# A change to a kernel

A Trainium2 kernel in Tile for eight cores. Each change is traced through the code before it is run; then its result is given, and at the end why.

## The inputs

From the reference program:

~~~python
D_MODEL = 1024
BATCH = 1
SEQ = 256
DEPTH = 2
CTX_LEN = 256
GRID_W = 64
N_DIFF_HEADS = 4
DIFF_HEAD_DIM = 64
DIFF_V_DIM = 2 * DIFF_HEAD_DIM
DIFF_WIDTH = N_DIFF_HEADS * DIFF_V_DIM
ROPE_FREQS = DIFF_HEAD_DIM // 4
ROPE_THETA = 10000.0
Q_BLOCK = 128
POOL_WINDOWS = (2, 4, 8, 16)
N_POOL_GROUPS = len(POOL_WINDOWS)
POOL_GROUP_DIM = D_MODEL // 8
POOL_WIDTH = N_POOL_GROUPS * POOL_GROUP_DIM
MIX_WIDTH = DIFF_WIDTH + POOL_WIDTH
MIX_IN_WIDTH = 3 * DIFF_WIDTH + POOL_WIDTH
CONV_WIDTH = 31
CONV_CH = D_MODEL
D_FF = 2816
N_MOD = 9
N_EVEN = (DEPTH + 1) // 2
N_ODD = DEPTH // 2
ALPHA = (2.0 * DEPTH) ** 0.25
BETA = (8.0 * DEPTH) ** -0.25
FFN_HALF = 0.5
LN_EPS = 1e-5
kernel_name = 'hybrid_diffattn_pool_conformer_dit'
_first_inputs = setup_float32
~~~

The reference program's inputs, by name, type and shape, before any split over the cores:

~~~text
x: bfloat16 [1, 256, 1024]
c: bfloat16 [1, 1024]
ctx: bfloat16 [1, 256, 1024]
c_ctx: bfloat16 [1024]
w_ada: bfloat16 [2, 1024, 9216]
b_ada: bfloat16 [2, 9216]
ln_g: bfloat16 [2, 3, 1024]
ln_b: bfloat16 [2, 3, 1024]
w_ffn_in: bfloat16 [2, 2, 1024, 5632]
w_ffn_out: bfloat16 [2, 2, 2816, 1024]
w_mix_in: bfloat16 [1, 1024, 2048]
w_mix_out: bfloat16 [1, 1024, 1024]
lam_q1: bfloat16 [1, 64]
lam_k1: bfloat16 [1, 64]
lam_q2: bfloat16 [1, 64]
lam_k2: bfloat16 [1, 64]
subln_g: bfloat16 [1, 128]
w_pool: bfloat16 [1, 4, 128, 128]
pool_scale: bfloat16 [1, 512]
w_c1: bfloat16 [1, 1024, 2048]
b_c1: bfloat16 [1, 2048]
w_dw: bfloat16 [1, 31, 1024]
b_dw: bfloat16 [1, 1024]
conv_ln_g: bfloat16 [1, 1024]
conv_ln_b: bfloat16 [1, 1024]
w_c2: bfloat16 [1, 1024, 1024]
b_c2: bfloat16 [1, 1024]
~~~

## The kernel

This version passes the check below. Parts that the changes do not touch are left out, as marked.

~~~python
import math
from contextlib import ExitStack
import ml_dtypes
import numpy as np
import concourse.bass as bass
from concourse import mybir
F32 = mybir.dt.float32
I32 = mybir.dt.int32
BF = mybir.dt.bfloat16
ALU = mybir.AluOpType
AF = mybir.ActivationFunctionType
AX = mybir.AxisListType
G8 = [list(range(8))]
ALPHA = math.sqrt(2.0)
EPS = 1e-5
LAM0 = 0.8 - 0.6
RM, RB, RC = 1594946432.0, -2.2533779, 2.28256796
def input_shard_spec():
    return {"w_ffn_out": (None, None, ("core_a", "core_b", "hbm"), None)}
def _rope_tables():
    t = np.arange(256)
    pos = np.stack([t // 64, t % 64]).astype(np.float32)
    inv = (np.float32(10000.0) ** (-np.arange(16, dtype=np.float32) / np.float32(16))).astype(np.float32)
    p = np.arange(128)
    axis, pair, f = (p // 32) % 2, (p // 16) % 2, p % 16
    ang = pos[axis] * inv[f][:, None]
    rot = np.zeros((128, 128), np.float32)
    src = np.where(pair == 0, p + 16, p - 16)
    rot[src, p] = np.where(pair == 0, -1.0, 1.0)
    return np.cos(ang).astype(np.float32), np.sin(ang).astype(np.float32), rot
def _pool_bands():
    out = np.zeros((8, 2, 128, 128), np.float32)
    for r in range(8):
        win, half = (2, 4, 8, 16)[r % 4], r // 4
        for c in range(128):
            pos = half * 128 + c
            lo, hi = max(pos - win // 2, 0), min(pos - win // 2 + win, 256)
            col = np.zeros(256, np.float32)
            col[lo:hi] = 1.0 / (hi - lo)
            col[pos] -= 1.0
            out[r, :, :, c] = col.reshape(2, 128)
    return out
def kernel(tc, ins, outs):
# ... lines 44 to 51 left out
    ET = mybir.EngineType
    with ExitStack() as es:
# ... lines 54 to 56 left out
        py = es.enter_context(tc.psum_pool(name="py", bufs=2))
        pz = es.enter_context(tc.psum_pool(name="pz", bufs=2))
        pst = es.enter_context(tc.psum_pool(name="pst", bufs=1))
        def T(shape, dt, name):
            return sb.tile(shape, dt, name=name)
        def PS(shape, dt=F32, name="mm"):
            return pm.tile(shape, dt, name=name, tag="mm")
        def bc(ap, n):
            return ap.unsqueeze(2).to_broadcast([ap.shape[0], ap.shape[1], n])
        def bk(ap, k):
            return ap.unsqueeze(1).to_broadcast([ap.shape[0], k, ap.shape[1]])
        def mrg(ap):
            return ap.rearrange("p k c t -> p k (c t)")
        V, A, PE = nc.vector, nc.scalar, nc.tensor
        m0 = T([128, 16, 2], F32, "m0")
        m1a = T([128, 24, 2], F32, "m1a")
        m1b = T([128, 32, 2], F32, "m1b")
        m2 = T([128, 72, 2], F32, "m2")
        evs = [[T([128, 9, 4, 16], BF, f"ev{i}_{h}") for h in range(2)] for i in range(4)]
        a2as = [[T([128, 8, 4, 16], BF, f"a2a{i}_{h}") for h in range(2)] for i in range(4)]
        rsr = [T([128, 8, 16], F32, f"rsr{i}") for i in range(4)]
        mixr = T([128, 8, 2, 16], BF, "mixr")
        convr = T([128, 8, 2, 16], BF, "convr")
        outr = [[T([128, 256], BF, f"outr{i}_{q}") for q in range(4)] for i in range(2)]
        cc = es.enter_context(tc.collective(
            replica_groups=G8,
            shared_outs=[t[:] for t in [m0, m1a, m1b, m2, mixr, convr] + rsr + sum(outr + evs + a2as, [])],
            sems=64))
        es.enter_context(tc.manual_schedule(engines={ET.PE, ET.SP, ET.DVE, ET.Activation, ET.Pool}))
        nsem = [0]
        def sem():
            nsem[0] += 1
            return cc.sems[nsem[0] - 1]
        def allgather(dst, src, pat):
            s = sem()
            inc = cc.remote_dma_broadcast_einops(dst, src, remote_sem=s, repeat=pat)
            cc.wait_inc(s, inc, acquire=[dst])
        def alltoall(dst, src, pat):
            s = sem()
            inc = cc.remote_dma_broadcast_einops(dst, src, remote_sem=s, rearrange=pat)
            cc.wait_inc(s, inc, acquire=[dst])
        def ek(i, k):
            return evs[i][k // 4][:, 0:8, k % 4, :]
        def ekx(i, k):
            return evs[i][k // 4][:, :, k % 4, :]
        def put_shift(i, b):
            for h in range(2):
                V.tensor_copy(out=evs[i][h][:, 8], in_=bc(b[:, 4 * h:4 * h + 4], 16))
# ... lines 105 to 118 left out
        adA = wk.tile([128, 8, 1152], BF, name="adA", tag="ada", bufs=1)
        ad0, ad1a, ad1b = adA[:, :, 0:256], adA[:, :, 256:640], adA[:, :, 640:1152]
        xcs = wk.tile([128, 2, 2, 1024], BF, name="xcs", tag="big8", bufs=1)
        xs, cs = xcs[:, 0], xcs[:, 1]
        ada, ba = ins["w_ada"], ins["b_ada"]
        def ada_src(l, off, n):
            return ada[l].rearrange("(k p) n -> p k n", p=128)[:, :, bass.ds(pid * n + off, n)]
        def dma(out, in_, after=None):
            d = nc.sync.dma_start(out=out, in_=in_)
            if after is not None:
                tc.add_manual_dep(d.ins, after.ins.name,
                                  mybir.DependencyInfo(mybir.DependencyClass.Sync, mybir.DependencyReason.DATA),
                                  reason="release this group of loads")
            return d
        dma(xs[:, 0], ins["x"][0, 0:128, :])
        for kk in range(0, 8, 4):
            dma(ad0[:, kk:kk + 4, :], ada_src(0, 0, 256)[:, kk:kk + 4])
        def ba_rows(st, r, l, off, n):
            dma(st[r:r + n, :], ba[l, bass.ds(pid * n * 128 + off, n * 128)].rearrange("(r f) -> r f", f=128))
# ... lines 138 to 140 left out
        class Ffn:
            def __init__(self, l, i):
                self.w1 = wk.tile([128, 8, 2, 352], BF, name="w1", tag="w1", bufs=3)
                self.w2 = wk.tile([128, 3, 1024], BF, name="w2", tag="w2", bufs=3)
                self.src = ins["w_ffn_in"][l, i].rearrange("(k p) (g n) -> p k g n", p=128, g=2)[:, :, :, bass.ds(pid * 352, 352)]
                self.so = ins["w_ffn_out"][l, i]
            def load1(self, kk, g, after=None):
                dma(self.w1[:, kk:kk + 4, g, :], self.src[:, kk:kk + 4, g, :], after)
            def load2(self, after=None):
                dma(self.w2[:, 0:2, :], self.so[0:256, :].rearrange("(j p) n -> p j n", p=128), after)
                dma(self.w2[0:96, 2, :], self.so[256:352, :])
            def load(self, after=None):
                for i, (kk, g) in enumerate(((0, 0), (4, 0), (0, 1), (4, 1))):
                    self.load1(kk, g, after if i == 0 else None)
                self.load2()
        W = [Ffn(0, 0)]
# ... lines 157 to 164 left out
        V.memset(junk[:], 0.0)
        def warm(n):
            ps = PS([128, 512])
            for _ in range(n):
                PE.matmul(ps[:], lhsT=junk[:, 0:128], rhs=junk[:], start=True, stop=True)
        def rsqrt(rs, v, tmp):
            y, h = tmp
            V.tensor_scalar(out=y.bitcast(I32), in0=v.bitcast(I32), scalar1=-0.5, scalar2=RM, op0=ALU.mult, op1=ALU.add)
            yield
            V.tensor_tensor(out=h, in0=y, in1=y, op=ALU.mult)
            yield
            V.tensor_tensor(out=h, in0=h, in1=v, op=ALU.mult)
            yield
            yield V.scalar_tensor_tensor(out=h, in0=h, scalar=RB, in1=h, op0=ALU.add, op1=ALU.mult)
            Norm.rs_op[0] = V.scalar_tensor_tensor(out=rs, in0=h, scalar=RC, in1=y, op0=ALU.add, op1=ALU.mult)
# ... lines 180 to 189 left out
        class ModVec:
            def __init__(self, adw, ntile, bias, dst, pool=None):
                self.adw, self.n, self.bias, self.dst = adw, ntile, bias, dst
                self.ps = (pool or pm).tile([128, ntile, 2], F32, name="mod", tag="z" if pool else "mm")
            def mm(self, lo, hi):
                for t in range(lo, hi):
                    for k in range(8):
                        PE.matmul(self.ps[:, t, :], lhsT=self.adw[:, k, t * 128:(t + 1) * 128], rhs=silc[:, :, k],
                                  start=(k == 0), stop=(k == 7))
            def send(self):
                loc = wk.tile([128, self.n, 2], F32, name="mloc", tag=f"mloc{self.n}", bufs=1)
                r = V.tensor_tensor(out=loc[:], in0=self.ps[:], in1=bc(self.bias, 2), op=ALU.add)
                allgather(self.dst[:].rearrange("p (r t) s -> p r t s", r=8), loc[:], "R p t s -> S p R t s")
                return r
        def modvec(adw, ntile, bias, dst):
            mod = ModVec(adw, ntile, bias, dst)
            mod.mm(0, ntile)
            return mod.send()
        s0 = T([128, 8, 2], F32, "s0")
        def to_T(src, a, hi=None, lo=None):
            ps = [pool.tile([128, 4, 128], BF, name="xT", tag=tag) for pool, tag in (lo or (pm, "mm"), hi or (py, "y"))]
            for k in range(8):
                PE.transpose(ps[k // 4][:, k % 4, :], src[:, a, k * 128:(k + 1) * 128], ident)
            return ps
        def mod_in(xt, s):
            hm = wk.tile([128, 8, 128], BF, name="hm", tag="hm", bufs=4)
            for k in range(4):
                V.tensor_scalar(out=hm[:, k, :], in0=xt[0][:, k, :], scalar1=s0[:, k, s:s + 1], scalar2=m0[:, k, s:s + 1],
                                op0=ALU.mult, op1=ALU.add)
            for k in range(4, 8):
                A.activation(hm[:, k, :], xt[1][:, k - 4, :], AF.Identity, bias=m0[:, k, s:s + 1], scale=s0[:, k, s:s + 1])
            return hm
        def own_resid(xt, name, hs=(0, 1), h=None):
            if h is None:
                h = T([128, 8, 16], F32, name)
            for i in hs:
                V.tensor_scalar(out=h[:, 4 * i:4 * i + 4], in0=xt[i][:, :, bass.ds(pidv * 16, 16)], scalar1=ALPHA, scalar2=None, op0=ALU.mult)
            return h
        gt = T([128, 5, 8], F32, "gt")
        def gate(idx, src_ap, mul):
            V.tensor_scalar(out=gt[:, idx, :], in0=src_ap, scalar1=mul, scalar2=None, op0=ALU.mult)
            return gt[:, idx, :]
        class Chunk:
            def __init__(self, rhs, w, recv, rs=None, shift=False):
                self.rhs, self.w, self.recv, self.rs, self.shift = rhs, w, recv, rs, shift
            def g_mm(self, j, gu, ks=range(8)):
                m = 96 if j == 2 else 128
                if j == 0 and gu == 0 and 0 in ks:
                    self.a = wk.tile([128, 3, 128], BF, name="act", tag="act")
                    self.ps = {}
                if gu == 0 and 0 in ks:
                    self.ps[j] = PS([128, 2, 144 if self.shift else 128])
                for k in ks:
                    PE.matmul(self.ps[j][0:m, gu, :], lhsT=self.w.w1[:, k, gu, j * 128:j * 128 + m], rhs=self.rhs(k),
                              start=(gu == 0 and k == 0), stop=(k == 7), skip_group_check=True)
            def silu(self, j):
                m = 96 if j == 2 else 128
                if j == 0:
                    self.sl, self.sc = {}, {}
                self.sl[j] = wk.tile([128, 128], F32, name="sl", tag="sl", bufs=3)
                if self.rs is None:
                    A.activation(self.sl[j][0:m, :], self.ps[j][0:m, 0, :], AF.Silu)
                    return
                if self.shift:
                    if j == 0:
                        self.w.bias = wk.tile([128, 3, 2], F32, name="bw", tag="bw")
                    V.tensor_copy(out=self.w.bias[0:m, j, :], in_=self.ps[j][0:m, :, 128])
                self.sc[j] = wk.tile([128, 2, 128], F32, name="sc", tag="sc", bufs=3)
                V.tensor_tensor(out=self.sc[j][0:m], in0=self.ps[j][0:m, :, 0:128], in1=bk(self.rs[0:m], 2), op=ALU.mult)
                A.activation(self.sl[j][0:m, :], self.sc[j][0:m, 0, :], AF.Silu, bias=self.w.bias[0:m, j, 0:1])
            def mul(self, j):
                m = 96 if j == 2 else 128
                if self.rs is None:
                    V.tensor_tensor(out=self.a[0:m, j, :], in0=self.sl[j][0:m, :], in1=self.ps[j][0:m, 1, :], op=ALU.mult)
                else:
                    V.scalar_tensor_tensor(out=self.a[0:m, j, :], in0=self.sc[j][0:m, 1, :], scalar=self.w.bias[0:m, j, 1:2],
                                           in1=self.sl[j][0:m, :], op0=ALU.add, op1=ALU.mult)
            def mm1x(self, j):
                for ks in (range(4), range(4, 8)):
                    for gu in range(2):
                        self.g_mm(j, gu, ks)
            def mm1(self, j, mul=True):
                self.mm1x(j)
                self.silu(j)
                if mul:
                    self.mul(j)
            def mm2(self, js, ds=range(8)):
                if 0 in js and 0 in ds:
                    self.ys = [py.tile([128, 4, 128], F32, name="y", tag="y") for _ in range(2)]
                for j in js:
                    for d in ds:
                        m = 96 if j == 2 else 128
                        self.end = PE.matmul(self.ys[d // 4][:, d % 4, :], lhsT=self.w.w2[0:m, j, d * 128:(d + 1) * 128], rhs=self.a[0:m, j, :],
                                             start=(j == 0 and d % 4 == 0), stop=(j == 2), skip_group_check=True)
            def send(self, mid=None):
                s = sem()
                inc = 0
                for hh in range(2):
                    if hh == 1 and mid is not None:
                        mid()
                    part = wk.tile([128, 8, 4, 16], BF, name="part", tag=f"part{hh}")
                    self.sent = A.copy(out=part[:], in_=self.ys[hh][:].rearrange("p k (s t) -> p s k t", s=8))
                    inc += cc.remote_dma_broadcast_einops(self.recv[hh][:], part[:], remote_sem=s, rearrange="R p S k t -> S p R k t")
                cc.wait_inc(s, inc, acquire=[t[:] for t in self.recv])
            def fold_mm(self):
                self.zt = pz.tile([128, 8, 16], F32, name="z", tag="z")
                for h in range(2):
                    for r in range(8):
                        PE.matmul(self.zt[:, 4 * h:4 * h + 4, :].rearrange("p k t -> p (k t)"), lhsT=ident,
                                  rhs=self.recv[h][:, r].rearrange("p k t -> p (k t)"), start=(r == 0), stop=(r == 7))
            def fold_vec(self, g, hres, hook=None):
                self.ln = Norm(self.zt[:], 16, g, hres, hook)
        class Norm:
            rs_op = [None]
            def __init__(self, y, n, g=None, hres=None, hook=None):
                self.n = n
                self.zbq = wk.tile([128, 8, 2, n], BF, name="zbq", tag=f"zbq{n}")
# ... lines 307 to 312 left out
                t = wk.tile([128, 8, n], F32, name="zt", tag=f"zt{n}")
                z = wk.tile([128, 8, n], F32, name="zs", tag=f"zs{n}")
# ... lines 315 to 321 left out
            def stats(self):
                n = self.n
                self.st = pst.tile([128, 2, n], F32, name="st", tag="st")
                for k in range(8):
                    PE.matmul(self.st[:].rearrange("p i t -> p (i t)"), lhsT=ones[:], rhs=self.zbq[:, k].rearrange("p i t -> p (i t)"),
                              start=(k == 0), stop=(k == 7))
            def center(self):
                n = self.n
                q = wk.tile([128, 4, n], F32, name="nq", tag=f"nq{n}", bufs=4)
                self.q = [q[:, i, :] for i in range(4)]
                self.rs = self.q[1]
                self.zc = wk.tile([128, 8, n], F32, name="zc", tag=f"zc{n}", bufs=4 if n == 16 else 1)
            def mu(self):
                V.tensor_copy(out=self.q[3], in_=self.st[:, 0, :])
            def mu2(self):
                V.tensor_tensor(out=self.q[2], in0=self.q[3], in1=self.q[3], op=ALU.mult)
            def var(self):
                V.scalar_tensor_tensor(out=self.q[0], in0=self.st[:, 1, :], scalar=EPS, in1=self.q[2], op0=ALU.add, op1=ALU.subtract)
            def sub(self):
                V.tensor_tensor(out=self.zc[:], in0=self.z, in1=bk(self.st[:, 0, :], 8), op=ALU.subtract)
            def norm(self, g, hooks=()):
                hooks = dict(hooks)
                self.last = hooks.pop(4, None)
                n = self.n
                self.center()
                self.zg = wk.tile([128, 8, n], F32, name="zg", tag=f"zg{n}", bufs=2 if n == 16 else 1)
                self.mu()
                self.sub()
                self.mu2()
                self.var()
                for i, _ in enumerate(rsqrt(self.rs, self.q[0], self.q[2:4])):
                    if i == 1:
                        V.tensor_tensor(out=self.zg[:], in0=self.zc[:], in1=bc(g, n), op=ALU.mult)
                    if i in hooks:
                        hooks[i]()
            def out(self, o, b, then=(None, None)):
                hs = (slice(0, 4), slice(4, 8))
                for h in hs:
                    V.tensor_tensor(out=self.zg[:, h], in0=self.zg[:, h], in1=bk(self.rs, 4), op=ALU.mult)
                if self.last is not None:
                    self.last()
                for h, f in zip(hs, then):
                    self.done = V.tensor_tensor(out=o[:, h], in0=self.zg[:, h], in1=bc(b[:, h], self.n), op=ALU.add)
                    if f is not None:
                        f()
            def again(self, o, g, b, eng):
                n = self.n
                eng.tensor_tensor(out=self.zc[:], in0=self.zc[:], in1=bc(g, n), op=ALU.mult)
                eng.tensor_tensor(out=self.zc[:], in0=self.zc[:], in1=bk(self.rs, 8), op=ALU.mult)
                eng.tensor_tensor(out=o, in0=self.zc[:], in1=bc(b, n), op=ALU.add)
            def send_early(self, gb, ev, rsd, hook=None):
                hm = wk.tile([128, 8, self.n], BF, name="hmo", tag=f"hmo{self.n}")
                self.center()
                gain = lambda h: V.tensor_tensor(out=hm[:, 4 * h:4 * h + 4], in0=self.zc[:, 4 * h:4 * h + 4], in1=bc(gb[0][:, 4 * h:4 * h + 4], self.n), op=ALU.mult)
                self.sub()
                self.mu()
                for h, f in enumerate((self.mu2, self.var)):
                    gain(h)
                    allgather(ev[h][:, 0:8], hm[:, 4 * h:4 * h + 4], "R p k t -> S p R k t")
                    if h == 0 and hook is not None:
                        hook()
                    f()
                for _ in rsqrt(self.rs, self.q[0], self.q[2:4]):
                    pass
                self.done = self.rs_op[0]
                return lambda: allgather(rsd[:], self.rs, "R p t -> S p R t")
            def send(self, gb, ev, hooks=()):
                hm = wk.tile([128, 8, self.n], BF, name="hmo", tag=f"hmo{self.n}")
                self.norm(gb[0][:], hooks)
                self.out(hm[:], gb[1][:], [
                    lambda h=h: allgather(ev[h][:, 0:8], hm[:, 4 * h:4 * h + 4, :], "R p k t -> S p R k t") for h in range(2)])
        nv = [0]
        def vec8():
            nv[0] += 1
            return T([128, 8], F32, f"v8_{nv[0]}")
# ... lines 397 to 400 left out
        V.tensor_copy(out=vG[:], in_=psG[:, 0:5])
        loc = modvec(ad0, 2, vG[:, 0:2], m0)
        xt.append(to_T(xs, 1, lo=(pz, "z")))
        warm(3)
        W[0].load1(0, 1, loc)
        W[0].load1(4, 1)
# ... lines 407 to 410 left out
        for kk in range(0, 8, 4):
# ... lines 412 to 436 left out
        def mod_affine(li, shift, scale):
            g, b = vec8(), vec8()
            V.scalar_tensor_tensor(out=g[:], in0=scale, scalar=1.0, in1=lng[:, li * 8:li * 8 + 8], op0=ALU.add, op1=ALU.mult)
            V.scalar_tensor_tensor(out=b[:], in0=scale, scalar=1.0, in1=lnb[:, li * 8:li * 8 + 8], op0=ALU.add, op1=ALU.mult)
            V.tensor_tensor(out=b[:], in0=b[:], in1=shift, op=ALU.add)
            return g, b
        vA = T([128, 128], F32, "vA")
        lng, lnb = vA[:, 18:66], vA[:, 66:114]
        lnA = T([128, 2, 48], F32, "lnA")
        def resid(out, ln, li, eng=V):
            ln.again(out, lnA[:, 0, li * 8:li * 8 + 8], lnA[:, 1, li * 8:li * 8 + 8], eng)
        def slot(cur, prev, g, hres, gb, ev, early=(), nwarm=0):
            for j in range(2):
                cur.mm1(j, j == 0)
                if len(early) > j:
                    early[j]()
            prev.fold_mm()
            prev.fold_vec(g() if callable(g) else g, hres, lambda: cur.mul(1))
            if xct:
                own_resid(xct.pop(), None, (1,), hc[-1])
            cur.mm1(2, False)
            prev.ln.stats()
            prev.ln.send(gb() if callable(gb) else gb, ev, {0: lambda: cur.mul(2)})
            cur.mm2((0, 1))
            cur.mm2((2,))
            cur.send()
            if nwarm:
                warm(nwarm)
        def rslot(cur, prev=None, g=None, hres=None, then=None, ln=None, stats=True):
            cur.mm1x(0)
            if ln is not None and stats:
                ln.stats()
            cur.mm1x(1)
            def silus():
                cur.silu(0)
                cur.silu(1)
            if ln is not None:
                then(ln, silus)()
            else:
                silus()
            if prev is None:
                cur.mul(0)
                cur.mm1(2, False)
                cur.mul(1)
                cur.mul(2)
                for j in range(3):
                    cur.mm2((j,))
                cur.send()
                return
            prev.fold_mm()
            prev.fold_vec(g, hres, lambda: cur.mul(0))
            cur.mul(1)
            cur.mm1x(2)
            cur.mm2((0,), range(4))
            prev.ln.stats()
            cur.silu(2)
            mid = then(prev.ln, lambda: cur.mul(2))
            cur.mm2((0,), range(4, 8))
            cur.mm2((1,))
            cur.mm2((2,))
            cur.send(mid)
        mv = {}
        vH = T([128, 13], F32, "vH")
        def mod00():
            mv["loc"] = modvec(ad1a, 3, vG[:, 2:5], m1a)
            psA = PS([128, 128], BF)
            PE.transpose(psA[:], stA[:], ident)
            V.tensor_copy(out=vA[:], in_=psA[:])
            psH = PS([128, 32], BF)
            PE.transpose(psH[:], stH[:], ident[0:32, 0:32])
            V.tensor_copy(out=vH[:], in_=psH[:, 0:13])
        def mod0():
            mv["g0l"] = gate(0, m1a[:, 0:8, 0], 0.5)
            mv["g0c"] = gate(1, m1a[:, 0:8, 1], 0.5)
        hmc, hc, xct = [], [], []
        flat = T([128, 4, 8, 128], BF, "flat")
        def flatten(ev, i):
            for h in range(2):
                V.tensor_copy(out=flat[:, i, 4 * h:4 * h + 4].rearrange("p k (r t) -> p k r t", r=8), in_=ev[h][:, 0:8].rearrange("p r k t -> p k r t"))
        def ctx_in(a, hi):
            t = to_T(cs, a, hi)
            hmc.append(mod_in(t, 1))
            hc.append(own_resid(t, f"hc{a}", (0,)))
            xct.append(t)
        h1 = T([128, 8, 2, 16], F32, "h1")
        def first():
            mod00()
            for kk in range(0, 8, 4):
                dma(ad1b[:, kk:kk + 4, :], ada_src(0, 5120, 512)[:, kk:kk + 4], mv["loc"] if kk == 0 else None)
            dma(wmi[:, :, 1, :], srcm[:, :, 1, :])
            dma(wmi[:, :, 0, :], srcm[:, :, 0, :])
            ctx_in(0, (pz, "z"))
        def gbl0():
            mv["gbl"] = mod_affine(0, m1a[:, 8:16, 0], m1a[:, 16:24, 0])
            return mv["gbl"]
# ... lines 532 to 549 left out
        ctxB = Chunk(lambda k: hmc[1][:, k, :], W[0], a2as[3])
        slot(ctxA, latB, g0l, hl[1][:], gbl, evs[1],
             early=(lambda: ctx_in(1, (pz, "z")),))
        W.append(Ffn(0, 1))
        W[1].load1(0, 0, ctxA.sent)
        for kk, gu in ((4, 0), (0, 1), (4, 1)):
            W[1].load1(kk, gu)
        modvec(ad1b, 4, vH[:, 0:4], m1b)
        slot(ctxB, ctxA, g0c, hc[0][:], gbc, evs[2])
        psB = PS([128, 64], BF)
        PE.transpose(psB[:], stB[0:64, :], ident[0:64, 0:64])
        vB = T([128, 64], F32, "vB")
        V.tensor_copy(out=vB[:], in_=psB[:])
        dwt = wk.tile([128, 31, 128], BF, name="dwt", tag="big8", bufs=1)
        def dwt_part(lo, hi):
            for t in range(lo, hi):
                nc.gpsimd.tensor_scalar(out=dwt[:, t, :], in0=ident, scalar1=vB[:, 16 + t:17 + t], scalar2=None, op0=ALU.mult)
        dwt_part(0, 9)
        wmo = wk.tile([128, 8, 1024], BF, name="wmo", tag="wsq", bufs=1)
        srco = ins["w_mix_out"][0].rearrange("(k p) n -> p k n", p=128)
        for kk in (0, 2):
            dma(wmo[:, kk:kk + 2], srco[:, kk:kk + 2], ctxB.sent if kk == 0 else None)
        def lam1(lame):
            nlam = T([128, 1], F32, "nlam")
            V.scalar_tensor_tensor(out=nlam[:], in0=lame[:, 1:2], scalar=-LAM0, in1=lame[:, 0:1], op0=ALU.add, op1=ALU.subtract)
            return nlam
        def proj(out, g, ev):
            for k in range(8):
                i = PE.matmul(out, lhsT=wmi[:, k, g, :], rhs=ek(ev, k), start=(k == 0), stop=(k == 7))
            return i
        qT = T([128, 128], BF, "qT")
# ... lines 581 to 583 left out
        psq = pz.tile([128, 2, 128], F32, name="psq", tag="z")
        rcol = T([128, 1], F32, "rcol")
        bv = T([128, 128], F32, "bv")
        def lat_k(a):
            pk = PS([128, 128])
            proj(pk[:], 1, a)
            raw = wk.tile([128, 128], BF, name="raw", tag="raw")
            A.copy(out=raw[:], in_=pk[:])
            t1 = wk.tile([128, 128], F32, name="rt1", tag="rt1")
            return raw, t1, pk
        def rope_cos(t1, pk, a):
            V.tensor_tensor(out=t1[:], in0=pk[:], in1=rope[:, 0, a * 128:(a + 1) * 128], op=ALU.mult)
        def rotate(raw):
            pr = PS([128, 128])
            PE.matmul(pr[:], lhsT=mats[:, 1, :], rhs=raw[:], start=True, stop=True)
            return pr
        def rope_sin(pr, sin):
            t2 = wk.tile([128, 128], F32, name="rt2", tag="rt2")
            V.tensor_tensor(out=t2[:], in0=pr[:], in1=sin, op=ALU.mult)
            return t2
        def rope_add(out, t1, t2):
            V.tensor_tensor(out=out, in0=t1[:], in1=t2[:], op=ALU.add)
        def lat_vu(a):
            pv = PS([128, 256])
            for k in range(8):
                i = PE.matmul(pv[:], lhsT=flat[:, a, k, :], rhs=wmi[:, k, 2:4, :].rearrange("p g n -> p (g n)"),
                              start=(k == 0), stop=(k == 7))
            A.copy(out=vs[:, a, :], in_=pv[:, 0:128])
            A.copy(out=us[:, a, :], in_=pv[:, 128:256])
            return i
        def ctx_k(a):
            pk = PS([128, 128])
            i = proj(pk[:], 1, a)
            A.copy(out=kT[:, a, :], in_=pk[:])
            return i
        def ctx_v3():
            pv = pz.tile([128, 128], F32, name="pv3", tag="z")
            for k in range(8):
                PE.matmul(pv[:], lhsT=flat[:, 3, k, :], rhs=wmi[:, k, 2, :], start=(k == 0), stop=(k == 7))
            V.scalar_tensor_tensor(out=vs[:, 3, :], in0=pv[:], scalar=rcol[:], in1=bv[:], op0=ALU.mult, op1=ALU.add)
        def ctx_k3():
            pk = PS([128, 144])
            for k in range(8):
                PE.matmul(pk[:], lhsT=wmi[:, k, 1, :], rhs=ekx(3, k), start=(k == 0), stop=(k == 7))
            bk3 = T([128, 1], F32, "bk3")
            V.tensor_copy(out=bk3[:], in_=pk[:, 128:129])
            kr = T([128, 128], F32, "kr")
            V.tensor_tensor(out=kr[:], in0=pk[:, 0:128], in1=rs3, op=ALU.mult)
            V.tensor_scalar(out=kT[:, 3, :], in0=kr[:], scalar1=bk3[:], scalar2=None, op0=ALU.add)
        def ctx_v(a):
            pv = pz.tile([128, 128], F32, name="pv2", tag="z")
            for k in range(8):
                PE.matmul(pv[:], lhsT=flat[:, a, k, :], rhs=wmi[:, k, 2, :], start=(k == 0), stop=(k == 7))
            (A.copy if a == 2 else V.tensor_copy)(out=vs[:, a, :], in_=pv[:])
        ad2 = wk.tile([128, 8, 1152], BF, name="ad2", tag="ada", bufs=1)
# ... lines 639 to 662 left out
        qraw = wk.tile([128, 128], BF, name="raw", tag="qraw")
        t1q = wk.tile([128, 128], F32, name="rt1", tag="rt1q")
        ctxB.fold_vec(g0c, hc[1][:])
        V.tensor_copy(out=qraw[:], in_=qsrc)
        V.tensor_tensor(out=t1q[:], in0=qsrc, in1=rope[:, 0, bass.ds(half * 128, 128)], op=ALU.mult)
        ctxB.ln.stats()
        A.preload_act_table_set("natural_log_exp_and_others")
        lame = T([128, 2], F32, "lame")
# ... lines 671 to 678 left out
        put_shift(3, gbc[1])
        ctxB.ln.send_early(gbc, evs[3], rsr[3])()
        rs3 = rsr[3][:].rearrange("p r t -> p (r t)")
        dwt_part(9, 22)
        for kk in (4, 6):
            dma(wmo[:, kk:kk + 2], srco[:, kk:kk + 2], ctxB.ln.done if kk == 4 else None)
        def ada2(c0, c1):
            return ada_src(1, 0, 1152)[:, :, c0:c1]
        for c0, c1 in ((0, 256), (256, 704)):
            dma(ad2[:, :, c0:c1], ada2(c0, c1))
        dma(ad2[:, 0:4, 704:1152], ada2(704, 1152)[:, 0:4])
        W.append(Ffn(1, 0))
        rope_add(qT[:], t1q, rope_sin(pr, rope[:, 1, bass.ds(half * 128, 128)]))
        sc = [py.tile([128, 4, 128], F32, name="sc", tag="y") for _ in range(2)]
        sm = T([128, 14], F32, "sm")
        pex = T([128, 2, 512], BF, "pex")
        for h in range(2):
            A.copy(out=flat[:, 3, 4 * h:4 * h + 4].rearrange("p k (r t) -> p k r t", r=8), in_=evs[3][h][:, 0:8].rearrange("p r k t -> p k r t"))
        ctx_k3()
        ctx_v(2)
# ... lines 699 to 721 left out
        po = [pz.tile([128, 128], F32, name="po", tag="z") for _ in range(2)]
# ... lines 723 to 744 left out
        on = T([128, 128], BF, "on")
        V.tensor_scalar(out=on[:], in0=o1[:], scalar1=rr[:, 2:3], scalar2=1.0 - LAM0, op0=ALU.mult, op1=ALU.mult)
        pot = PS([128, 128], BF)
        PE.transpose(pot[:], on[:], ident)
        mk = V.tensor_scalar(out=mixs[:, :, 0, :], in0=pot[:].rearrange("p (s t) -> p s t", s=8),
                        scalar1=vA[:, 122:123], scalar2=None, op0=ALU.mult)
        alltoall(mixr[:], mixs[:], "R p S c t -> S p R c t")
        W[1].load2(mk)
        dma(ad2[:, 4:8, 704:1152], ada2(704, 1152)[:, 4:8])
        gb = mod_affine(1, m1b[:, 8:16, 0], m1b[:, 16:24, 0])
        g2 = gate(2, m1b[:, 24:32, 0], 0.5)
        put_shift(0, gb[1])
        mod2 = ModVec(ad2, 9, vH[:, 4:13], m2, pz)
        mod2.mm(0, 5)
        dwt_part(22, 31)
        def square_mm(w, rhs, g5, hres, gb, pair, nwarm):
            lns = []
            def mm(out, r, ds):
                for d in ds:
                    for k in range(8):
                        PE.matmul(out[:, d, :], lhsT=w[:, k, d * 128:(d + 1) * 128], rhs=r(k), start=(k == 0), stop=(k == 7))
            def norm(a, ps):
                lns.append(Norm(ps, 16, g5, hres[:, :, a, :]))
            def send(a):
                (nwarm[a] if callable(nwarm[a]) else lambda: warm(nwarm[a]))()
                lns[a].send_early(gb, evs[pair + a], rsr[pair + a])()
            if rhs(0, None) is not None:
                ps = pz.tile([128, 8, 32], F32, name="ysq", tag="z")
                mm(ps, lambda k: rhs(k, None), range(8))
                warm(3)
                for a in range(2):
                    norm(a, ps[:, :, 16 * a:16 * a + 16])
                lns[0].stats()
                send(0)
                lns[1].stats()
                mod2.mm(5, 9)
            else:
                pss = [pz.tile([128, 8, n], F32, name="ysq", tag="z") for n in (16, 32)]
                mm(pss[0], lambda k: rhs(k, 0), range(8))
                mm(pss[1], lambda k: rhs(k, 2), range(6))
                norm(0, pss[0][:])
                lns[0].stats()
                mm(pss[1], lambda k: rhs(k, 2), range(6, 8))
                send(0)
                norm(1, pss[1][:, :, 16:32])
            return lns
        mixv = mixr[:].rearrange("p (c h) x t -> p h x c t", c=2)
        h2 = T([128, 8, 2, 16], F32, "h2")
        for i in range(2):
            V.tensor_scalar(out=lnA[:, i, :], in0=vA[:, 18 + 48 * i:66 + 48 * i], scalar1=ALPHA, scalar2=None, op0=ALU.mult)
        for a, c in enumerate((latA, latB)):
            resid(h1[:, :, a, :], c.ln, 0)
        lnm = square_mm(wmo, lambda k, a: mixv[:, k % 4, k // 4], m1b[:, 0:8, 0], h1, gb, 0, (3,))
        def chunks(w, pair, recv):
            return [Chunk(lambda k, a=a: (ek if a else ekx)(pair + a, k), w, a2as[recv + a], rsr[pair + a][:].rearrange("p r t -> p (r t)"), a == 0)
                    for a in range(2)]
        def early(gb, i):
            return lambda ln, hook: ln.send_early(gb, evs[i], rsr[i], hook)
        f2 = chunks(W[1], 0, 0)
        f3 = chunks(W[2], 2, 2)
        def f2a(ln, hook):
            r = early(gb, 1)(ln, hook)
            mod2.send()
            return r
        rslot(f2[0], then=f2a, ln=lnm[1], stats=False)
        W[2].load1(0, 0, lnm[1].done)
        W[2].load1(4, 0)
        for a in range(2):
            resid(h2[:, :, a, :], lnm[a], 1)
        gb2 = mod_affine(2, m2[:, 0:8, 0], m2[:, 8:16, 0])
        put_shift(2, gb2[1])
        W[2].load1(0, 1, f2[0].sent)
        W[2].load1(4, 1)
        h3 = T([128, 8, 2, 16], F32, "h3")
        rslot(f2[1], f2[0], g2, h2[:, :, 0, :], early(gb2, 2))
        W[2].load2(f2[1].sent)
        resid(h3[:, :, 0, :], f2[0].ln, 2)
        wc1 = T([128, 8, 2, 128], BF, "wc1")
        srcc = ins["w_c1"][0].rearrange("(k p) (g n) -> p k g n", p=128, g=2)[:, :, :, bass.ds(pid * 128, 128)]
        wc2 = wk.tile([128, 8, 1024], BF, name="wc2", tag="wsq", bufs=1)
        srcw = ins["w_c2"][0].rearrange("(k p) n -> p k n", p=128)
        g3 = gate(3, m2[:, 16:24, 0], 0.5)
        gb3 = mod_affine(3, m2[:, 24:32, 0], m2[:, 32:40, 0])
        put_shift(0, gb3[1])
        rslot(f3[0], f2[1], g2, h2[:, :, 1, :], early(gb2, 3))
        for g in range(2):
            dma(wc1[:, :, g, :], srcc[:, :, g, :], f3[0].sent if g == 0 else None)
# ... lines 832 to 836 left out
        for kk in (0, 2):
# ... lines 838 to 843 left out
        def glu_mm(a):
# ... lines 845 to 853 left out
            sc = wk.tile([128, 2, 128], F32, name="sc", tag="sc", bufs=3)
            rs = rsr[a][:].rearrange("p r t -> p (r t)")
            V.tensor_tensor(out=sc[:, 1, :], in0=pa[:, 1, 0:128], in1=rs, op=ALU.mult)
            sg = wk.tile([128, 128], F32, name="sg", tag="sg")
# ... lines 858 to 861 left out
        def glu(a, sc, sg):
            V.scalar_tensor_tensor(out=zp[:, 15 + a * 128:143 + a * 128], in0=sg[:], scalar=1.0, in1=sc[:, 0, :], op0=ALU.add, op1=ALU.mult)
        def dwconv(pc, lo, hi, taps):
            for t in taps:
                PE.matmul(pc[:, 0:hi - lo], lhsT=dwt[:, t, :], rhs=zp[:, t + lo:t + hi], start=(t == taps[0]), stop=(t == taps[-1]))
# ... lines 867 to 875 left out
        for kk in (4, 6):
            dma(wc2[:, kk:kk + 2], srcw[:, kk:kk + 2], f3[1].ln.done if kk == 4 else None)
        pc = py.tile([128, 144], F32, name="pc", tag="y")
# ... lines 879 to 883 left out
        pc = py.tile([128, 144], F32, name="pc", tag="y")
# ... lines 885 to 896 left out
        mk = V.tensor_tensor(out=zcv[:, :, 1, :], in0=pc[:, 16:144].rearrange("p (s t) -> p s t", t=16),
                             in1=acc[0][:, 16:144].rearrange("p (s t) -> p s t", t=16), op=ALU.add)
        alltoall(convr[:], zcv[:], "R p S c t -> S p R c t")
        W[3].load(mk)
        GP = nc.gpsimd
# ... lines 902 to 904 left out
        h4b = T([128, 8, 2, 16], F32, "h4b")
# ... lines 906 to 910 left out
        cst = pst.tile([128, 2, 32], F32, name="cst", tag="st")
# ... lines 912 to 918 left out
        def csub(a):
            V.tensor_tensor(out=cz[a][:], in0=convr[:, :, a, :], in1=bk(cst[:, 0, 16 * a:16 * a + 16], 8), op=ALU.subtract)
        def cmul(a):
            V.tensor_tensor(out=cz[a][:], in0=cz[a][:], in1=bc(vB[:, 0:8], 16), op=ALU.mult)
        csub(0)
        V.tensor_tensor(out=cn[:, 2, :], in0=cn[:, 3, :], in1=cn[:, 3, :], op=ALU.mult)
        V.scalar_tensor_tensor(out=cn[:, 0, :], in0=cst[:, 1, :], scalar=EPS, in1=cn[:, 2, :], op0=ALU.add, op1=ALU.subtract)
        for i, _ in enumerate(rsqrt(cn[:, 1, :], cn[:, 0, :], (cn[:, 2, :], cn[:, 3, :]))):
            (lambda: cmul(0), lambda: None, lambda: None, lambda: None)[i]()
        cact = T([128, 2, 8, 16], BF, "cact")
        for a in range(2):
            V.tensor_tensor(out=cz[a][:], in0=cz[a][:], in1=bk(cn[:, 1, 16 * a:16 * a + 16], 8), op=ALU.mult)
            V.tensor_tensor(out=cz[a][:], in0=cz[a][:], in1=bc(vB[:, 8:16], 16), op=ALU.add)
            A.activation(cact[:, a], cz[a][:], AF.Silu)
            if a == 0:
                csub(1)
                cmul(1)
        gb = mod_affine(4, m2[:, 48:56, 0], m2[:, 56:64, 0])
        g4 = gate(4, m2[:, 64:72, 0], 0.5)
        put_shift(2, gb[1])
        h5 = T([128, 8, 2, 16], F32, "h5")
        lnc = square_mm(wc2, lambda k, a: None if a is None else cact[:, a, k, :] if a < 2 else cact[:, :, k, :], m2[:, 40:48, 0], h4b, gb, 2, (0,))
        f4 = chunks(W[3], 2, 0)
        brow = T([64, 256], BF, "brow")
        for q in range(4):
# ... lines 944 to 946 left out
        def finish(ln):
            fin = wk.tile([128, 2, 4, 16], BF, name="fin", tag="fin")
            sc = wk.tile([64, 32], F32, name="fsc", tag="fsc")
            col = wk.tile([64, 1], F32, name="fcol", tag="fcol")
            ln.center()
            ln.mu()
            ln.sub()
            ln.mu2()
            gain = lambda i: V.tensor_tensor(out=fin[:, i], in0=ln.zc[:].rearrange("p (q i) t -> p i q t", i=2)[:, i],
                                             in1=bc(lng[:, 40:48].rearrange("p (q i) -> p i q", i=2)[:, i], 16), op=ALU.mult)
            gain(0)
            ln.var()
            gain(1)
            steps = rsqrt(None, ln.q[0], ln.q[2:4])
            next(steps)
            next(steps)
            V.tensor_tensor(out=sc[:, 0:16], in0=ln.q[2][0:64, :], in1=diag[:], op=ALU.mult)
            next(steps)
            next(steps)
            V.scalar_tensor_tensor(out=sc[:, 16:32], in0=ln.q[3][0:64, :], scalar=RC, in1=sc[:, 0:16], op0=ALU.add, op1=ALU.mult, accum_out=col[:])
            return fin, col
        def emit(fc, a):
            fin, col = fc
            fsb = wk.tile([64, 256], BF, name="fsb", tag="fsb")
            pf = PS([64, 2, 128], BF)
            for i in range(2):
                PE.transpose(pf[:, i, :], fin[:, i].rearrange("p q t -> p (q t)"), ident)
            V.scalar_tensor_tensor(out=fsb[:], in0=pf[:].rearrange("p i f -> p (i f)"), scalar=col[:], in1=brow[:], op0=ALU.mult, op1=ALU.add)
            for q in range(4):
                allgather(outr[a][q][:], fsb[16 * q:16 * q + 16, :], "R p c -> S (R p) c")
            for q in range(4):
                nc.sync.dma_start(out=outs[0][0, a * 128:(a + 1) * 128, 256 * q:256 * q + 256], in_=outr[a][q][:])
        rslot(f4[0], then=early(gb, 3), ln=lnc[1])
        for a in range(2):
            resid(h5[:, :, a, :], lnc[a], 4)
        fins = []
        def final(ln, hook):
            hook()
            fins.append(finish(ln))
        rslot(f4[1], f4[0], g4, h5[:, :, 0, :], final)
        fin0, = fins
# ... lines 988 to 993 left out
~~~

## The check

Each version is built for the chip and then run in the instruction-level simulator with its race detector on. The run must end, and the outputs must be finite and agree with the reference within bounds. A version can fail by a data race, a semaphore race, a deadlock, NaN or inf, wrong values, a read of memory that it has not written, or a refusal by the build. The simulator fills memory that was never written with NaN and refuses most reads of bytes that still belong to an earlier tile. Tile gives a tile its slot at its first write; tiles of one tag take their slots in the order in which the code first writes them, while other ready work may be reordered; a deadlock over slots is found when the kernel is built. The race detector takes semaphore waits and drains, with what follows from them, as order. Queue order serves between TensorE's matmuls and transposes, except in the row-tile case below; on another engine it does not order a compute instruction's write after an earlier compute instruction's read, whatever the distance. It also counts as data races, when nothing orders them, two engines on one PSUM bank and 32-partition quadrant, reads included; two matmuls from different row tiles of one tiling mode into one bank and quadrant; and two Pool instructions in which different Q7 cores both read or both write the same 16 partitions, the cores being counted from each operand's start partition. A wait on an engine's compute instruction covers its earlier compute instructions. Most reads of SBUF or PSUM bytes last written under another tensor's name are refused, padding included.

## Change 1, to the kernel above

~~~diff
--- before.py
+++ after.py
@@ -77,10 +77,10 @@
         rsr = [T([128, 8, 16], F32, f"rsr{i}") for i in range(4)]
         mixr = T([128, 8, 2, 16], BF, "mixr")
         convr = T([128, 8, 2, 16], BF, "convr")
-        outr = [[T([128, 256], BF, f"outr{i}_{q}") for q in range(4)] for i in range(2)]
+        outr = [T([128, 4, 256], BF, f"outr{i}") for i in range(2)]
         cc = es.enter_context(tc.collective(
             replica_groups=G8,
-            shared_outs=[t[:] for t in [m0, m1a, m1b, m2, mixr, convr] + rsr + sum(outr + evs + a2as, [])],
+            shared_outs=[t[:] for t in [m0, m1a, m1b, m2, mixr, convr] + rsr + outr + sum(evs + a2as, [])],
             sems=64))
         es.enter_context(tc.manual_schedule(engines={ET.PE, ET.SP, ET.DVE, ET.Activation, ET.Pool}))
         nsem = [0]
@@ -369,20 +369,23 @@
                 eng.tensor_tensor(out=self.zc[:], in0=self.zc[:], in1=bc(g, n), op=ALU.mult)
                 eng.tensor_tensor(out=self.zc[:], in0=self.zc[:], in1=bk(self.rs, 8), op=ALU.mult)
                 eng.tensor_tensor(out=o, in0=self.zc[:], in1=bc(b, n), op=ALU.add)
-            def send_early(self, gb, ev, rsd, hook=None):
+            def send_early(self, gb, ev, rsd, hooks=()):
+                hooks = dict(hooks)
+                run = lambda k: hooks[k]() if k in hooks else None
                 hm = wk.tile([128, 8, self.n], BF, name="hmo", tag=f"hmo{self.n}")
                 self.center()
                 gain = lambda h: V.tensor_tensor(out=hm[:, 4 * h:4 * h + 4], in0=self.zc[:, 4 * h:4 * h + 4], in1=bc(gb[0][:, 4 * h:4 * h + 4], self.n), op=ALU.mult)
                 self.sub()
                 self.mu()
                 for h, f in enumerate((self.mu2, self.var)):
-                    gain(h)
+                    self.sent = gain(h)
                     allgather(ev[h][:, 0:8], hm[:, 4 * h:4 * h + 4], "R p k t -> S p R k t")
-                    if h == 0 and hook is not None:
-                        hook()
+                    if h == 0:
+                        run("z")
                     f()
-                for _ in rsqrt(self.rs, self.q[0], self.q[2:4]):
-                    pass
+                run("g")
+                for i, _ in enumerate(rsqrt(self.rs, self.q[0], self.q[2:4])):
+                    run(i)
                 self.done = self.rs_op[0]
                 return lambda: allgather(rsd[:], self.rs, "R p t -> S p R t")
             def send(self, gb, ev, hooks=()):
@@ -467,22 +470,20 @@
             if ln is not None and stats:
                 ln.stats()
             cur.mm1x(1)
-            def silus():
+            def first():
                 cur.silu(0)
                 cur.silu(1)
+                cur.mul(0)
+                cur.mul(1)
             if ln is not None:
-                then(ln, silus)()
-            else:
-                silus()
-            if prev is None:
-                cur.mul(0)
-                cur.mm1(2, False)
-                cur.mul(1)
-                cur.mul(2)
+                cur.mm1x(2)
+                then(ln, {"g": first, 0: lambda: cur.silu(2), 3: lambda: cur.mul(2)})()
                 for j in range(3):
                     cur.mm2((j,))
                 cur.send()
                 return
+            cur.silu(0)
+            cur.silu(1)
             prev.fold_mm()
             prev.fold_vec(g, hres, lambda: cur.mul(0))
             cur.mul(1)
@@ -490,7 +491,7 @@
             cur.mm2((0,), range(4))
             prev.ln.stats()
             cur.silu(2)
-            mid = then(prev.ln, lambda: cur.mul(2))
+            mid = then(prev.ln, {"z": lambda: cur.mul(2)})
             cur.mm2((0,), range(4, 8))
             cur.mm2((1,))
             cur.mm2((2,))
@@ -567,8 +568,8 @@
         dwt_part(0, 9)
         wmo = wk.tile([128, 8, 1024], BF, name="wmo", tag="wsq", bufs=1)
         srco = ins["w_mix_out"][0].rearrange("(k p) n -> p k n", p=128)
-        for kk in (0, 2):
-            dma(wmo[:, kk:kk + 2], srco[:, kk:kk + 2], ctxB.sent if kk == 0 else None)
+        for k0, k1 in ((0, 2), (2, 4), (4, 5)):
+            dma(wmo[:, k0:k1], srco[:, k0:k1], ctxB.sent if k0 == 0 else None)
         def lam1(lame):
             nlam = T([128, 1], F32, "nlam")
             V.scalar_tensor_tensor(out=nlam[:], in0=lame[:, 1:2], scalar=-LAM0, in1=lame[:, 0:1], op0=ALU.add, op1=ALU.subtract)
@@ -680,13 +681,11 @@
         ctxB.ln.send_early(gbc, evs[3], rsr[3])()
         rs3 = rsr[3][:].rearrange("p r t -> p (r t)")
         dwt_part(9, 22)
-        for kk in (4, 6):
-            dma(wmo[:, kk:kk + 2], srco[:, kk:kk + 2], ctxB.ln.done if kk == 4 else None)
+        dma(wmo[:, 5:8], srco[:, 5:8], ctxB.ln.done)
         def ada2(c0, c1):
             return ada_src(1, 0, 1152)[:, :, c0:c1]
         for c0, c1 in ((0, 256), (256, 704)):
             dma(ad2[:, :, c0:c1], ada2(c0, c1))
-        dma(ad2[:, 0:4, 704:1152], ada2(704, 1152)[:, 0:4])
         W.append(Ffn(1, 0))
         rope_add(qT[:], t1q, rope_sin(pr, rope[:, 1, bass.ds(half * 128, 128)]))
         sc = [py.tile([128, 4, 128], F32, name="sc", tag="y") for _ in range(2)]
@@ -749,8 +748,7 @@
         mk = V.tensor_scalar(out=mixs[:, :, 0, :], in0=pot[:].rearrange("p (s t) -> p s t", s=8),
                         scalar1=vA[:, 122:123], scalar2=None, op0=ALU.mult)
         alltoall(mixr[:], mixs[:], "R p S c t -> S p R c t")
-        W[1].load2(mk)
-        dma(ad2[:, 4:8, 704:1152], ada2(704, 1152)[:, 4:8])
+        dma(ad2[:, :, 704:1152], ada2(704, 1152), mk)
         gb = mod_affine(1, m1b[:, 8:16, 0], m1b[:, 16:24, 0])
         g2 = gate(2, m1b[:, 24:32, 0], 0.5)
         put_shift(0, gb[1])
@@ -776,8 +774,10 @@
                     norm(a, ps[:, :, 16 * a:16 * a + 16])
                 lns[0].stats()
                 send(0)
+                mod2.mm(5, 9)
+                warm(1)
                 lns[1].stats()
-                mod2.mm(5, 9)
+                warm(1)
             else:
                 pss = [pz.tile([128, 8, n], F32, name="ysq", tag="z") for n in (16, 32)]
                 mm(pss[0], lambda k: rhs(k, 0), range(8))
@@ -794,20 +794,21 @@
             V.tensor_scalar(out=lnA[:, i, :], in0=vA[:, 18 + 48 * i:66 + 48 * i], scalar1=ALPHA, scalar2=None, op0=ALU.mult)
         for a, c in enumerate((latA, latB)):
             resid(h1[:, :, a, :], c.ln, 0)
-        lnm = square_mm(wmo, lambda k, a: mixv[:, k % 4, k // 4], m1b[:, 0:8, 0], h1, gb, 0, (3,))
+        lnm = square_mm(wmo, lambda k, a: mixv[:, k % 4, k // 4], m1b[:, 0:8, 0], h1, gb, 0, (0,))
         def chunks(w, pair, recv):
             return [Chunk(lambda k, a=a: (ek if a else ekx)(pair + a, k), w, a2as[recv + a], rsr[pair + a][:].rearrange("p r t -> p (r t)"), a == 0)
                     for a in range(2)]
         def early(gb, i):
-            return lambda ln, hook: ln.send_early(gb, evs[i], rsr[i], hook)
+            return lambda ln, hooks: ln.send_early(gb, evs[i], rsr[i], hooks)
         f2 = chunks(W[1], 0, 0)
         f3 = chunks(W[2], 2, 2)
-        def f2a(ln, hook):
-            r = early(gb, 1)(ln, hook)
+        def f2a(ln, hooks):
+            r = early(gb, 1)(ln, hooks)
             mod2.send()
             return r
         rslot(f2[0], then=f2a, ln=lnm[1], stats=False)
-        W[2].load1(0, 0, lnm[1].done)
+        W[1].load2(lnm[1].sent)
+        W[2].load1(0, 0)
         W[2].load1(4, 0)
         for a in range(2):
             resid(h2[:, :, a, :], lnm[a], 1)
@@ -937,7 +938,7 @@
         g4 = gate(4, m2[:, 64:72, 0], 0.5)
         put_shift(2, gb[1])
         h5 = T([128, 8, 2, 16], F32, "h5")
-        lnc = square_mm(wc2, lambda k, a: None if a is None else cact[:, a, k, :] if a < 2 else cact[:, :, k, :], m2[:, 40:48, 0], h4b, gb, 2, (0,))
+        lnc = square_mm(wc2, lambda k, a: None if a is None else cact[:, a, k, :] if a < 2 else cact[:, :, k, :], m2[:, 40:48, 0], h4b, gb, 2, (2,))
         f4 = chunks(W[3], 2, 0)
         brow = T([64, 256], BF, "brow")
         for q in range(4):
@@ -973,15 +974,15 @@
                 PE.transpose(pf[:, i, :], fin[:, i].rearrange("p q t -> p (q t)"), ident)
             V.scalar_tensor_tensor(out=fsb[:], in0=pf[:].rearrange("p i f -> p (i f)"), scalar=col[:], in1=brow[:], op0=ALU.mult, op1=ALU.add)
             for q in range(4):
-                allgather(outr[a][q][:], fsb[16 * q:16 * q + 16, :], "R p c -> S (R p) c")
-            for q in range(4):
-                nc.sync.dma_start(out=outs[0][0, a * 128:(a + 1) * 128, 256 * q:256 * q + 256], in_=outr[a][q][:])
+                allgather(outr[a][:, q, :], fsb[16 * q:16 * q + 16, :], "R p c -> S (R p) c")
+            for eng, q in ((nc.sync, 0), (nc.scalar, 2)):
+                eng.dma_start(out=outs[0][0, a * 128:(a + 1) * 128, 256 * q:256 * q + 512], in_=outr[a][:, q:q + 2, :].rearrange("p q c -> p (q c)"))
         rslot(f4[0], then=early(gb, 3), ln=lnc[1])
         for a in range(2):
             resid(h5[:, :, a, :], lnc[a], 4)
         fins = []
         def final(ln, hook):
-            hook()
+            hook["z"]()
             fins.append(finish(ln))
         rslot(f4[1], f4[0], g4, h5[:, :, 0, :], final)
         fin0, = fins
~~~

### Trace

1. The diff, in order.
 - `outr` becomes two `[128, 4, 256]` BF tiles, and `shared_outs` is edited to match.
 - `send_early` takes a dictionary of hooks keyed "z", "g", 0 to 3, and sets `self.sent`.
 - `rslot` in its `ln` branch issues `mm1x(2)` early and hands silu and mul work to the hooks (tags mm, sc, sl, bw, act).
 - The `wmo` loads are split 0:2, 2:4, 4:5, 5:8.
 - The `ad2` columns 704:1152 become one load after `mk`.
 - `W[1].load2(mk)` is removed, and `W[1].load2(lnm[1].sent)` appears after `rslot(f2[0], ...)` (tag w2).
 - `square_mm` moves `mod2.mm(5, 9)` before `lns[1].stats()` and adds warms; the warm counts become (0,) and (2,).
 - `emit` writes slices of `outr` and stores halves from SP and ACT.
 - `final` calls `hook["z"]()`.

2. `outr`. Eight tiles of 512 bytes per partition were 4096 bytes; two tiles of 2048 bytes give the same. `rsr + outr + sum(evs + a2as, [])` now joins flat tile lists with flattened nested lists, so every element has `t[:]`. The sum is sound.

3. `send_early`. `hooks=()` gives an empty dictionary, so the call `ctxB.ln.send_early(gbc, evs[3], rsr[3])()` runs no hook. With the `ln` dictionary the V order is sub, mu, gain(0), mu2, gain(1), var, `first`, then rsqrt. Does a hook disturb rsqrt's buffers? `y` is `q[2]`, `h` is `q[3]`, and mu2 in `q[2]` is read by var before y overwrites it. The hooks write `bias`, `sc`, `sl` and `a` only. rsqrt yields four times, at i = 0, 1, 2, 3, so `cur.silu(2)` runs after the first step, and `cur.mul(2)` runs at i = 3, before the final `rs` write. Neither needs that `rs`: the current chunk reads its own `self.rs`, which is `rsr[0]` for `f2[0]` and was sent by `lnm[0]`. For `f4[0]` it is `rsr[2]`, sent by `lnc[0]`. No missing key arises, because `run` tests membership.

4. `rslot`, `ln` branch, PE side. Three mm tiles are now open (j = 0, 1, 2) before any silu. The mm pool's depth is on a line left out; py, pz and pst take 2 + 2 + 1 = 5 of 8 banks, so at most 3 remain. Could PE wait for a slot that V frees only after PE proceeds? The V work in `send_early` needs `st`, whose stats matmuls precede `mm1x(1)` (for `f4[0]`) or the whole slot (for `f2[0]`). So even with two slots V frees tile 0 without PE reaching `mm2`. No cycle follows from the printed lines.

5. `rslot`, ACT and V side. `sc` and `sl` have bufs=3, and j = 0, 1, 2 take one each; all of the chunk's a-slices are written by `mul(0)`, `mul(1)`, `mul(2)` before `mm2((0,))`, `mm2((1,))`, `mm2((2,))` in program order. The second path passes `{"z": ...}`, and both `early` and `final` honour that key, so `mul(2)` is not lost.

6. `wmo`. Slices 0:2, 2:4, 4:5, 5:8 cover k = 0 to 7 once each, all before `square_mm(wmo, ...)` in program order. Every k has a writer.

7. `ad2`. `mod2.mm(0, 5)` reads columns 0:640, written by 0:256 and 256:704. `mod2.mm(5, 9)` reads 640:1152, and `dma(ad2[:, :, 704:1152], ada2(704, 1152), mk)` precedes both calls in the code. All eight k rows are in that one transfer. Closed.

8. `W[1].w2`. Who writes it before its first read? Its tile is made in `Ffn.__init__`; `__init__` there holds the tile calls and the source views `self.src` and `self.so`, with no load. The explicit loads for `W[1]` are `W[1].load1(0, 0, ctxA.sent)` and the loop over `(4, 0), (0, 1), (4, 1)`, which fill `w1` only. The sole printed writer of `w2` was `W[1].load2(mk)`, after the mix all-to-all, and that line is gone. Its replacement stands here:
 `rslot(f2[0], then=f2a, ln=lnm[1], stats=False)`
 `W[1].load2(lnm[1].sent)`
 What does that `rslot` do with `W[1]`? `f2 = chunks(W[1], 0, 0)`, so `cur.w` is `W[1]`. The `ln` branch runs `for j in range(3): cur.mm2((j,))`.
 - First trip: j = 0, d = 0 reads `self.w.w2[0:128, 0, 0:128]`.
 - A middle trip: j = 1, d = 4 reads `w2[0:128, 1, 512:640]`.
 - Last trip: j = 2, d = 7 reads `w2[0:96, 2, 896:1024]`.
 All 24 matmuls are traced before `load2` is called.

9. Could the tool order the load ahead of the matmuls anyway? Dependencies come from access history in program order: a DMA write traced after a matmul read is a write after a read, so the DMA must wait for the matmul. The explicit dependence on `lnm[1].sent` does not lift that; it only adds another predecessor. That instruction is itself the gain issued inside this same `rslot`, so the call could not stand earlier without a missing attribute. The read therefore precedes the write on every schedule.

10. What do the matmuls find? The w2 tag has bufs=3 and tiles for `W[0]`, `W[1]`, `W[2]`, `W[3]`. The slot is given at the first write, and at this read `W[1].w2` has none. Whatever slot it could name has not been written under this tile's name: either bytes never written or those of another tile such as `W[0].w2`. This is a read of unwritten memory, met either when the reading instruction is placed or when it is executed. Some loads of `W[0]` lie in left-out lines; the verdict rests on the printed lines, where no other `W[1].load2` exists.

11. `square_mm`, mix case. `mod2.ps` and `ysq` hold the two z slots. `mod2.mm(5, 9)` follows `send(0)`, and no new z tile is made between. `lns[1].stats()` needs the single st bank, which frees after `lns[0]`'s V reads of `st` (sub, mu, var), none of which wait on later PE work. `warm(1)` tiles have no readers. No stall follows.

12. `emit`. `outr[a][:, q, :]` receives 8 × 16 = 128 partitions of 256 columns for each q. The stores take q = 0:2 to columns 0:512 and q = 2:4 to 512:1024; `p q c -> p (q c)` is contiguous. The Trainium skill states that a DMA issued from ACT is HWDGE like one from SP, and this is a plain copy without a cast, so the ACT queue is legal. Each gather's `cc.wait_inc` acquires its own slice before the stores in program order.

13. Weighing. The hooks, the `wmo` and `ad2` splits, the PE reordering and the output stores close on their lines. The `w2` load does not: `cur.mm2` for `f2[0]` reads `W[1].w2` before any instruction has written it, certain on every schedule. The forecast is a read of memory never written; whether a build-time check names it sooner is the remaining doubt.

Verdict before the run: it reads memory that it has not written, or goes out of bounds (chance of passing: 4 in 100).

### Result

The version read memory that it had not written, or went out of bounds.

~~~text
concourse.bass_interp.WorkerFailure: Worker process crashed during simulation: 1 (exit code 1), 2 (exit code 1), 3 (exit code 1), 7 (exit code 1), 8 (exit code 1)
Worker 1 raised RuntimeError: Attempt to read data for sbuf tensor w2_798 (id: 108) accessed memory that's uninitialized
(The other workers' errors are in this exception's `raised`, and on stderr.)
~~~

## Trying a fix

Steps 8 to 10 of the trace found this fault. `w2_798` in the message is the tile named `w2` of `W[1]`; Worker 1 is the first of the listed workers to report the same unwritten read. The load must precede `cur.mm2` yet follow `gain(1)`; `f2a` is that place.

~~~diff
--- before.py
+++ after.py
@@ -805,8 +805,8 @@
         def f2a(ln, hooks):
             r = early(gb, 1)(ln, hooks)
+            W[1].load2(ln.sent)
             mod2.send()
             return r
         rslot(f2[0], then=f2a, ln=lnm[1], stats=False)
-        W[1].load2(lnm[1].sent)
         W[2].load1(0, 0)
         W[2].load1(4, 0)
~~~

`f2a` runs before the `mm2` loop, so both transfers of `load2` are traced before the 24 matmuls, covering `w2[:, 0:2]` and `w2[0:96, 2]`. Their gate, the second gain on `lnm[1]`, needs none of those matmuls, so no cycle arises. The tag has three slots and `W[1]` is its second tile; no bytes are added. The early death may have hidden a race in the reordered hooks or the final stores, which keeps some doubt. Chance of passing: 83 in 100.

The patched version passed the check.

The run confirms that `load2` inside `f2a` feeds `cur.mm2`, and the patch cures the fault; the patched version was not run on a chip. It keeps the gate on `gain(1)` and gives up no part of the change. A "g" hook, run after `gain(1)`, could also hold the call. "first of the listed workers to report the same unwritten read" goes too far: only Worker 1's error is printed. It names no owner of the tile; that the tile is that of `W[1]` follows from the code, and the patch bears it out.

## Why change 1 failed

Tile takes dependencies from program order: a load traced after a read of its tile is a write after that read, so no wait can put it first. This comes from Tile's dependency tracking. Before the change, `W[1].load2(mk)` stood ahead of `rslot(f2[0], ...)` and protected these reads. A chip would multiply by whatever bytes the slot then held, since the program itself places the read before the load; not run.

The trace in hindsight. Steps 8 and 9 decided it.

Step 9 has one false remark: "the call could not stand earlier without a missing attribute". `self.sent` is set in `send_early`, which `rslot` runs through `then` before the `mm2` loop, and the patched version calls `W[1].load2(ln.sent)` right there. The finding does not rest on it.

The result settles the doubt of step 13: the build let the read through and the simulator refused it as uninitialized. Steps 4 and 10 noted left-out lines (the mm pool's depth, loads of `W[0]`); the verdict rested on the printed ones.

To carry over. When a load is moved behind a helper call to release it from an instruction inside that helper, check whether the same helper also issues the first read of the loaded tile; Tile orders by program order, so a load traced after the read cannot feed it.
